# A change to a kernel

A Trainium2 kernel in raw Bass. Each change is traced through the code before it is run; then its result is given, and at the end why.

## The inputs

From the reference program:

~~~python
D_MODEL = 1024
BATCH = 1
SEQ = 512
DEPTH = 1
GRID_W = 64
CTX_LEN = 256
RET_HEADS = 4
RET_DK = 128
RET_DV = 128
RET_CHUNK = 128
GLA_HEADS = 4
GLA_DK = 64
GLA_DV = 128
GLA_RANK = 16
GLA_TAU = 16.0
GLA_CHUNK = 64
RET_WIDTH = RET_HEADS * RET_DV
GLA_WIDTH = GLA_HEADS * GLA_DV
D_MIX = RET_WIDTH + GLA_WIDTH
D_FF = 2816
N_MOD = 9
ROPE_BASE = 10000.0
EPS = 1e-6
IN_WIDTHS = (RET_HEADS * RET_DK, RET_HEADS * RET_DK, RET_WIDTH, RET_WIDTH,
             GLA_HEADS * GLA_DK, GLA_HEADS * GLA_DK, GLA_WIDTH, GLA_WIDTH, GLA_RANK, GLA_RANK)
IN_COLS = sum(IN_WIDTHS)
IN_SPLITS = tuple(int(v) for v in np.cumsum(IN_WIDTHS)[:-1])
N_ATTN_HEADS = 8
HEAD_DIM = 64
ATTN_WIDTH = N_ATTN_HEADS * HEAD_DIM
N_RG_BLOCKS = 8
RG_WIDTH = 512
RG_BLOCK = RG_WIDTH // N_RG_BLOCKS
MIX_WIDTH = ATTN_WIDTH + RG_WIDTH
IN_COLS_2 = 3 * ATTN_WIDTH + 2 * RG_WIDTH
DILATED_PATTERNS = ((128, 1), (512, 4), (2048, 16))
BAND_BLOCK = 64
ROPE_THETA = 10000.0
CONV_WIDTH = 4
RG_C = 8.0
def setup_inputs(seed=0):
    out = dict(first_inputs(seed))
    for name, value in second_inputs(seed + 1).items():
        if name != "x":
            out[name + "_2"] = value
    return out
def setup_inputs(seed=0):
    import zlib
    import numpy as np
    out = dict(_drawn_inputs(seed))
    spreads = {}
    factors = {'norm1_w': 5.843,
     'ret_norm_w': 6.61,
     'gla_norm_w': 6.976,
     'norm3_w': 6.271,
     'rg_a_b_2': 8.0,
     'rg_x_b_2': 8.0,
     'norm_cross_g_2': 8.0,
     'norm_mem_g_2': 6.988,
     'norm_mlp_g_2': 5.491}
    for name, (base, spread) in spreads.items():
        noise = np.random.default_rng([zlib.crc32(name.encode()), seed]).standard_normal(out[name].shape)
        drawn = base * np.exp(spread * noise) if base else spread * noise
        out[name] = jnp.asarray(drawn.astype(out[name].dtype))
    for name, factor in factors.items():
        out[name] = (out[name] * factor).astype(out[name].dtype)
    return out
~~~

## The kernel

This version passes the check below. Parts that the changes do not touch are left out, as marked.

~~~python
import math
from contextlib import ExitStack
import numpy as np
import concourse.bass as bass
from concourse import mybir
P = 128
D = 1024
KC = D // P
LAT, CTX = 512, 256
TOK = LAT + CTX
HALF = TOK // 2
DFF = 2816
# ... lines 13 to 15 left out
DFF2 = 4096
NMOD = 9
EPS = 1e-6
RING = 4
# ... lines 20 to 27 stand in the diff
assert sum(L1_SIZES) == FF
L1_UP = [sum(2 * g + 4 for g in L1_SIZES[:n]) for n in range(len(L1_SIZES))]
L1_DOWN = [L1_UP[n] + 2 * g for n, g in enumerate(L1_SIZES)]
PAIR0 = [sum(L1_SIZES[1:n]) for n in range(len(L1_SIZES))]
# ... lines 32 to 53 left out
N_PANELS = P_MLP + 2 * DFF2 // P
# ... lines 55 to 62 left out
N_VEC = _n
# ... lines 64 to 75 left out
DH = 64
# ... lines 77 to 79 left out
SCORE_BANKS = (0, 1, 6, 7)
# ... lines 81 to 86 left out
LR_COLS = 48
LR_ROWS = 112
# ... lines 89 to 95 left out
def build(nc, x_t, ctx_t, cond, ada_t, vecs, panels, lr_w, gate_w, decays, rope_grid, u_tab, level_masks, diag2, ident_h,
          ada_p, cond_t, mem_t, positions, rope_pp_h, window_bias, rg_w, out):
    f32, f32r, bf16, i32 = mybir.dt.float32, mybir.dt.float32r, mybir.dt.bfloat16, mybir.dt.int32
    ACT, ALU, AX = mybir.ActivationFunctionType, mybir.AluOpType, mybir.AxisListType
    ds = bass.ds
    with ExitStack() as stack:
        KB = 1024
        origin = -(-nc.sbuf_base // 64) * 64
        def at(name, cols, offset, dt=f32, rows=P):
            return nc.alloc_sbuf_tensor_at(name, [rows, cols], dt, offset=origin + offset)
        R_RAW, R_HI, R_LO, R_XL, R_XC, R_H, R_G = 0, 16 * KB, 32 * KB, 48 * KB, 64 * KB, 72 * KB, 120 * KB
        R_TMP, R_ADA, R_VEC = 168 * KB, 180 * KB, 202 * KB
        raw = at("raw", RING * PANEL, R_RAW)
        whi = at("whi", RING * PANEL, R_HI, f32r)
        wlo = at("wlo", RING * PANEL, R_LO, f32r)
        x_lat = at("x_lat", KC * LAT, R_XL)
        x_ctx = at("x_ctx", KC * CTX, R_XC)
        h_hi = at("h_hi", KC * TOK, R_H, f32r)
        h_lo = at("h_lo", KC * TOK, R_H + 24 * KB, f32r)
        g_hi = at("g_hi", KC * TOK, R_G, f32r)
        g_lo = at("g_lo", KC * TOK, R_G + 24 * KB, f32r)
        R_MORE = 207 * KB + 896
        g1_hi = at("g1_hi", 4 * TOK, R_G, f32r)
        g1_lo = at("g1_lo", 4 * TOK, R_G + 12 * KB, f32r)
        h32 = [at(f"h32_{kc}", TOK, R_G + (18 + 6 * (kc % 4) + 3 * (kc // 4)) * KB) for kc in range(KC)]
        t_hi = [at(f"t_hi{j}", 3 * HALF, R_G + 24 * KB + j * 4608, f32r) for j in range(4)]
        t_lo_at = [R_G + 42 * KB] + [R_MORE + j * 4608 for j in range(3)]
        t_lo = [at(f"t_lo{j}", 3 * HALF, t_lo_at[j], f32r) for j in range(4)]
        t32 = [at(f"t32_{j}", 3 * HALF, t_lo_at[j]) for j in range(4)]
        t4 = [at(f"t4_{e}", 2 * HALF, R_TMP + (3 + 6 * e) * KB) for e in range(2)]
        up_b = at("up_b", TOK, R_TMP)
        p7s = at("p7s", HALF, R_TMP + 6 * KB)
# ... lines 128 to 135 stand in the diff
        cond_w = at("cond_w", 32 * KC, R_TMP + 10 * KB + 128)
        ada_prod = at("ada_prod", D, R_ADA + 20 * KB, bf16)
        vec = at("vec", N_VEC, R_VEC)
# ... lines 139 to 146 stand in the diff
        ones_k = at("ones_k", P, R_VEC + 1824)
        lr_raw = at("lr_raw", KC * LR_COLS, R_VEC + 2368)
        gate_sb = [at("gate_sb_f", 256, R_VEC + 3904, rows=LR_ROWS), at("gate_sb_b", 256, R_MORE + 13824, rows=LR_ROWS)]
        ident = at("ident", P, R_VEC + 5440)
        rq = at("rq", HEADS * LAT, R_G)
        rk = at("rk", HEADS * TOK, R_G + 8 * KB)
        rg = at("rg", HEADS * LAT, R_G + 20 * KB)
        gg = at("gg", HEADS * LAT, R_G + 28 * KB)
        gf = at("gf", 2 * TOK, R_G + 36 * KB)
# ... lines 156 to 195 left out
        lsig = at("lsig", 16, R_VEC + 1568)
# ... lines 197 to 231 left out
        rg_h = at("rg_h", 2 * LAT, R_TMP)
        ps = stack.enter_context(nc.psum_tensor("ps", [P, 8 * 512], f32))
        def bank(b, n=512, c0=0):
            return ps[:, b * 512 + c0:b * 512 + c0 + n]
        sems = {}
        def sem(name):
            sems[name] = stack.enter_context(nc.semaphore(name))
            return sems[name]
        raw_ready = [sem(f"raw_ready{s}") for s in range(RING)]
# ... lines 241 to 247 stand in the diff
        condt_loaded, condt_ready, ada_mods = sem("condt_loaded"), sem("condt_ready"), sem("ada_mods")
        act_chain, dve_chain = sem("act_chain"), sem("dve_chain")
        mods_ready = sem("mods_ready")
        silu_done, up_evac, ghi_done, g_ready, down_evac = (sem(n) for n in ("silu_done", "up_evac", "ghi_done", "g_ready", "down_evac"))
        sq_ready, sum_done, stats_ready, root_ready, diag_ready, rstd_ready, xn_ready, hhi_done, h_ready = (
            sem(n) for n in ("sq_ready", "sum_done", "stats_ready", "root_ready", "diag_ready", "rstd_ready", "xn_ready", "hhi_done",
                             "h_ready"))
        out_done = sem("out_done")
        small_loaded = sem("small_loaded")
        mem_loaded, pos_loaded, win2_evac, cs_arg, cs_ready, rope2_done, bias_loaded, rg_loaded, cq_evac = (
            sem(n) for n in ("mem_loaded", "pos_loaded", "win2_evac", "cs_arg", "cs_ready", "rope2_done", "bias_loaded", "rg_loaded", "cq_evac"))
        a_scores, a_max, a_exp, a_prob, a_trans, a_copied, a_values = (
            sem(n) for n in ("a_scores", "a_max", "a_exp", "a_prob", "a_trans", "a_copied", "a_values"))
        rg_conv, rg_gates, rg_sig, rg_la, rg_exp, rg_v, rg_root, rg_hid = (
            sem(n) for n in ("rg_conv", "rg_gates", "rg_sig", "rg_la", "rg_exp", "rg_v", "rg_root", "rg_hid"))
        ls_exp, lsig_ready = sem("ls_exp"), sem("lsig_ready")
        lr_lo_done = sem("lr_lo_done")
        lr_split, lr_pe, lr_act, gate_act, gate_dve = (sem(n) for n in ("lr_split", "lr_pe", "lr_act", "gate_act", "gate_dve"))
        win_evac, rope_loaded, rope_done, u_loaded, masks_loaded = (
            sem(n) for n in ("win_evac", "rope_loaded", "rope_done", "u_loaded", "masks_loaded"))
        decay_made, exp_ready, s_ready, s_evac, pv_done = (sem(n) for n in ("decay_made", "exp_ready", "s_ready", "s_evac", "pv_done"))
        o_ready, o_copied, osq_ready, var_ready, oroot_ready, o_scaled, ohi_done, mix_ready = (
            sem(n) for n in ("o_ready", "o_copied", "osq_ready", "var_ready", "oroot_ready",
                             "o_scaled", "ohi_done", "mix_ready"))
        means_ready, rows_ready = sem("means_ready"), sem("rows_ready")
        mem_squared, mem_summed, mem_stats, mem_root, mem_inverse, mem_hi, mem_ready = (
            sem(n) for n in ("mem_squared", "mem_summed", "mem_stats", "mem_root", "mem_inverse", "mem_hi", "mem_ready"))
        lat_rows, gelu_done = sem("lat_rows"), sem("gelu_done")
        cum_ready, hdiag_ready, spread_ready = sem("cum_ready"), sem("hdiag_ready"), sem("spread_ready")
        rv_copied = sem("rv_copied")
        pair_rows = sem("pair_rows")
        last_ready = sem("last_ready")
        keys_ready = sem("keys_ready")
        h32_done, t_sums, t_rounded, t_ready, t4_rounded, t4_ready = (
            sem(n) for n in ("h32_done", "t_sums", "t_rounded", "t_ready", "t4_rounded", "t4_ready"))
        s_made, s_hi, s_lo, prod_done, seeded, x_silu, b_made, p1_made, g1_rounded, out_half = (
            sem(n) for n in ("s_made", "s_hi", "s_lo", "prod_done", "seeded", "x_silu", "b_made", "p1_made", "g1_rounded", "out_half"))
        qk_copied, v_centred = sem("qk_copied"), sem("v_centred")
        d_ready, x_ready, qk_ready, unit_ready, unit_dve, unit_act, ctx_arg, ctx_exp = (
            sem(n) for n in ("d_ready", "x_ready", "qk_ready", "unit_ready", "unit_dve", "unit_act", "ctx_arg", "ctx_exp"))
# ... lines 288 to 292 left out
        def halves(T):
            return [(0, 0, HALF), (1, HALF, HALF)] if T == TOK else [(0, 0, T)]
# ... lines 295 to 298 left out
        def apart_means():
            return ps[:, :].rearrange("p (t n) -> p t n", n=2 * 512)[:, :, 512:513].rearrange("p t o -> p (t o)")
# ... lines 301 to 308 left out
        def hidden_at(kc, token):
            return kc * TOK + token
        def vcol(name, j=0, n=1):
            return vec[:, VEC_AT[name] + j:VEC_AT[name] + j + n]
# ... lines 313 to 332 left out
        norms = [Norm(0, TOK, (sc(0), sc(1)), (md(0, 0), md(1, 0))),
                 Norm(1, TOK, (sc(2), sc(3)), (md(0, 3), md(1, 3))),
                 Norm(2, LAT, (sc(4),), (md(0, 6),)),
                 Norm(3, LAT, (vc("final_norm_w"),), None, True),
                 Norm(4, LAT, (sc(0),), None),
                 Norm(5, LAT, (vc("norm_cross_g_2"),), None),
# ... lines 339 to 393 left out
        SELF = attention_items(8, aq, ak, av, DH, LAT, 0, 0, 12)
# ... lines 395 to 414 left out
        WIN_BANK = {n: 2 * (first % RING) for n, (_, first, _) in enumerate(WIN)}
# ... lines 416 to 420 left out
        def unit_bank(u, a):
            return 4 * ((u + 1) % 2) + 2 * a
        def scores_of(a):
# ... lines 424 to 447 stand in the diff
                    sp.wait_ge(ada_used, ada_rows(k - ADA_RING + 1))
                sp.dma_start(ada_w[:, j * D:(j + 1) * D], ada_t[k]).then_inc(ada_ready[j], 16)
            def first_panel(p):
                s = p % RING
                if p >= RING:
                    sp.wait_ge(lo_done, p - RING + 1)
                    sp.dma_start(raw[:, s * PANEL:(s + 1) * PANEL], panels[p]).then_inc(raw_ready[s], 16)
# ... lines 455 to 475 left out
            with sp.Fori(P_WIN // RING, N_PANELS // RING) as i:
                for s in range(RING):
                    sp.wait_ge(lo_done, (i - 1) * RING + s + 1)
                    sp.dma_start(raw[:, s * PANEL:(s + 1) * PANEL],
                                 panels[ds(i * RING + s, 1)].rearrange("a p n -> (a p) n")).then_inc(raw_ready[s], 16)
            for kc in range(KC):
                sp.wait_ge(xn_ready, norms[7].xn0 + kc + 1)
                sp.dma_start(out[0, :, kc * LAT:(kc + 1) * LAT], x_lat[:, kc * LAT:(kc + 1) * LAT]).then_inc(out_done, 16)
            sp.wait_ge(out_done, 16 * KC)
        @block.gpsimd
        def _(pool):
            def gla_distances():
                for hp in range(2):
                    pool.wait_ge(cum_ready, hp + 1)
                    pool.wait_ge(panel_done, done(P_WOUT - 1))
                    for u in range(1, TOP + 1):
# ... lines 492 to 497 left out
                        for d in range(2):
                            c = (d if h < P else 2 + d) * LAT
                            src = cum[:, c:c + LAT].rearrange("p (n h) -> p n h", h=2 * h)
# ... lines 501 to 512 left out
            def low_operand(m, j):
# ... lines 514 to 520 left out
                else:
                    ins.then_inc(lo_done, 2)
            low_part(0, 0)
            low_part(1, 1)
            pool.wait_ge(h_ready, KC)
# ... lines 526 to 545 left out
        def _(act):
            chain = [0]
            def link(ins):
                chain[0] += 1
                ins.then_inc(act_chain, 1)
                act.wait_ge(act_chain, chain[0])
            def round_panel(s, turn, p_done=None):
                act.wait_ge(raw_ready[s], turn * 16)
                if p_done is not None:
                    act.wait_ge(panel_done, done(p_done))
                sl = slice(s * PANEL, (s + 1) * PANEL)
                act.activation(whi[:, sl], raw[:, sl], ACT.Copy).then_inc(hi_done, 1)
            def round_ahead(p0, i, c):
                q = p0 + c + 2
# ... lines 560 to 566 stand in the diff
                    act.wait_ge(sum_done, m.n * (KC - 1) + kc - 2)
                buf = act_a[:, 0:TOK] if kc == 0 else squares[kc % 2]
                for xs, n, c0, _ in m.segs():
                    ins = act.activation(buf[:, c0:c0 + n], xs[:, kc * n:(kc + 1) * n], ACT.Square)
                ins.then_inc(sq_ready, 1)
            def scaled_hi(m, kc):
                act.wait_ge(down_evac, x_final(m.n) + kc + 1)
                act.activation(split_of(m)[0][:, kc * LAT:(kc + 1) * LAT], x_lat[:, kc * LAT:(kc + 1) * LAT], ACT.Copy,
                               scale=m.A[0](kc)).then_inc(hhi_done, 1)
            def late_root(m):
                act.wait_ge(stats_ready, m.n + 1)
                act.activation(rms[:, 0:LT], bank(1, LT), ACT.Sqrt, bias=eps_t).then_inc(root_ready, 1)
            def square_both(kc):
# ... lines 580 to 584 left out
                act.activation(scaled, x, ACT.Square, scale=vcol("final_norm_w", kc)).then_inc(sq_ready, 1)
            def memory_squares():
                act.wait_ge(mem_loaded, 16)
                act.activation(mem_sq[:, :], x_ctx[:, :], ACT.Square).then_inc(mem_squared, 1)
            def memory_root():
                act.wait_ge(mem_stats, 1)
                act.activation(mem_rms[:, :], bank(7, 2), ACT.Sqrt, bias=eps_t).then_inc(mem_root, 1)
            def memory_hi():
                for kc in range(KC):
                    act.activation(h_hi[:, KC * LAT + kc * CTX:KC * LAT + (kc + 1) * CTX], x_ctx[:, kc * CTX:(kc + 1) * CTX], ACT.Copy,
                                   scale=vcol("norm_mem_g_2", kc)).then_inc(mem_hi, 1)
            def mix_root():
# ... lines 597 to 600 left out
                act.activation(r_mem[:, :], bank(5, CTX), ACT.Copy).then_inc(lat_rows, 1)
            def norm_parts(m):
                act.wait_ge(stats_ready, m.n + 1)
                act.activation(rms[:, 0:TILES], bank(4, TILES), ACT.Sqrt, bias=eps_t).then_inc(root_ready, 1)
                for j, (_, n, c0, _) in enumerate(m.segs()):
                    for kc in range(KC):
                        act.wait_ge(xn_ready, m.xn0 + j * KC + kc + 1)
                        b = (kc % 2) * TOK + c0
                        act.activation(h_hi[:, m.at(kc, c0):m.at(kc, c0) + n], prod[:, b:b + n], ACT.Identity, bias=m.B[j](kc))\
                            .then_inc(hhi_done, 1)
                    if j == 0:
# ... lines 612 to 630 stand in the diff
                    act.wait_ge(xn_ready, m.xn0 + kc + 1)
                    b = (kc % 2) * TOK
                    for j, (_, n, c0, _) in enumerate(m.segs()):
                        o = h_hi[:, m.at(kc, c0):m.at(kc, c0) + n]
                        if m.B is None:
                            ins = act.activation(o, prod[:, b + c0:b + c0 + n], ACT.Copy)
                        else:
                            ins = act.activation(o, prod[:, b + c0:b + c0 + n], ACT.Identity, bias=m.B[j](kc))
                    ins.then_inc(hhi_done, 1)
                    if m.n == 0:
# ... lines 641 to 648 stand in the diff
                f_per = RING // per_f
                def hidden(i, early=False):
                    for u in range(f_per):
# ... lines 652 to 657 left out
                        if not G["gated"]:
                            act.wait_ge(up_evac, f + 3)
                            act.activation(prod[:, b:b + T], act_a[:, b:b + T], ACT.Square)
                            act.activation(g_hi[:, ds(fo, T)], act_a[:, b:b + T], ACT.Square).then_inc(ghi_done, 1)
# ... lines 662 to 665 left out
                        src, dst = outputs(b0, T), columns_of(act_a, b, T)
                        act.activation(dst, src, ACT.Silu).then_inc(silu_done, 1)
                        act.wait_ge(up_evac, f + 3)
                        act.activation(g_hi[:, ds(fo, T)], prod[:, b:b + T], ACT.Copy).then_inc(ghi_done, 1)
                apart = G["n"] == 0 and G["layer"] == 2
# ... lines 671 to 795 left out
            def head_hi(j):
# ... lines 797 to 799 left out
                src = rg[:, j * LAT:(j + 1) * LAT]
# ... lines 801 to 813 left out
            def gate_unit(n):
# ... lines 815 to 819 left out
                for b in range(2):
                    ins = act.activation(y[:, b * HALF:(b + 1) * HALF], bank(1 + 4 * hp + 2 * b, HALF), ACT.Identity,
                                         bias=vcol(("gla_gate_b_f", "gla_gate_b_b")[d], hp))
# ... lines 823 to 954 left out
            def unit_copy(hp, u):
                for m in (-1,) if u == 2 else (MASKED, TOP - 1, TOP) if u == TOP else ():
# ... lines 957 to 963 left out
                    for a in range(2):
# ... lines 965 to 967 left out
                        elif m == MASKED:
                            c0 = a * TILES * LAT
                            dst = s_gla[:, c0:c0 + LT * (LAT + P)].rearrange("p (t i) -> p t i", t=LT)
                            src = bank(b).rearrange("p (t i) -> p t i", t=LT)
# ... lines 972 to 1065 left out
            def exponential(A, n):
# ... lines 1067 to 1072 left out
                src = row if A is SELF else bank(SCORE_BANKS[n % 4], A["keys"])
# ... lines 1074 to 1120 left out
            def cross_queries():
                for j in range(4):
                    q = P_CQ + j + 2
                    round_panel(q % RING, q // RING + 1, q - RING)
                    if j == 0:
# ... lines 1126 to 1133 stand in the diff
            act.wait_ge(condt_loaded, 16)
# ... lines 1135 to 1140 stand in the diff
            act.wait_ge(cond_loaded, 16)
            act.activation(cond_b[:, :], cond_b[:, :], ACT.Silu).then_inc(cond_ready, 1)
            first_layer()
# ... lines 1144 to 1148 left out
            act.dma_start(x_ctx[:, :], mem_t).then_inc(mem_loaded, 16)
            act.dma_start(pos_i[:, :], positions.partition_broadcast(P)).then_inc(pos_loaded, 16)
# ... lines 1151 to 1183 left out
        def _(dve):
            chain = [0]
            def link(ins):
                chain[0] += 1
                ins.then_inc(dve_chain, 1)
                dve.wait_ge(dve_chain, chain[0])
# ... lines 1190 to 1202 left out
                    link(dve.tensor_tensor(mods[:, c:c + n], mods[:, c:c + n], vcol("ada_b", parts[0] * KC, n), ALU.add))
            def norm_scale(j, row, part, w):
                link(dve.scalar_tensor_tensor(scales[:, j * KC:(j + 1) * KC], mod(row, part), 1.0, vcol(w, 0, KC), ALU.add, ALU.mult))
# ... lines 1206 to 1236 left out
            def scaled_lo(m, kc):
                dve.wait_ge(hhi_done, H_BEFORE[m.n] + kc + 1)
                hi, lo = (a[:, kc * LAT:(kc + 1) * LAT] for a in split_of(m))
                dve.scalar_tensor_tensor(lo, x_lat[:, kc * LAT:(kc + 1) * LAT], m.A[0](kc), hi.bitcast(f32), ALU.mult, ALU.subtract)\
                    .then_inc(h_ready, 1)
            def norm_parts(m):
                token_factors(m)
                dve.wait_ge(rstd_ready, m.spreads + 1)
                for j, (xs, n, c0, _) in enumerate(m.segs()):
                    for kc in range(KC + 1):
# ... lines 1247 to 1250 left out
                        if kc > 0:
# ... lines 1252 to 1256 left out
                            dve.scalar_tensor_tensor(h_lo[:, sl], prod[:, b:b + n], m.B[j](k), h_hi[:, sl].bitcast(f32), ALU.add, ALU.subtract)\
                                .then_inc(h_ready, 1)
                            dve.wait_ge(h_ready, H_BEFORE[m.n] + j * KC + k + 1)
# ... lines 1260 to 1265 left out
            def norm(m):
                if m.n:
                    token_factors(m)
                dve.wait_ge(rstd_ready, m.spreads + 1)
# ... lines 1270 to 1275 stand in the diff
                            o = xs[:, kc * n:(kc + 1) * n] if m.last else prod[:, b + c0:b + c0 + n]
                            ins = dve.scalar_tensor_tensor(o, xs[:, kc * n:(kc + 1) * n], m.A[j](kc), bank(6 + j, n),
                                                           ALU.mult, ALU.mult)
                        ins.then_inc(xn_ready, 1)
                    if kc > 0 and not m.last:
                        k = kc - 1
                        b = (k % 2) * TOK
                        dve.wait_ge(hhi_done, H_BEFORE[m.n] + k + 1)
                        dve.wait_ge(xn_ready, m.xn0 + k + 1)
                        for j, (_, n, c0, _) in enumerate(m.segs()):
                            sl = slice(m.at(k, c0), m.at(k, c0) + n)
                            src = prod[:, b + c0:b + c0 + n]
                            if m.B is None:
                                ins = dve.tensor_tensor(h_lo[:, sl], src, h_hi[:, sl].bitcast(f32), ALU.subtract)
                            else:
                                ins = dve.scalar_tensor_tensor(h_lo[:, sl], src, m.B[j](k), h_hi[:, sl].bitcast(f32),
# ... lines 1292 to 1297 stand in the diff
                dve.wait_ge(mem_squared, 1)
                dve.tensor_reduce(out=mem_sum[:, :], in_=mem_sq[:, :].rearrange("p (k n) -> p n k", k=KC), axis=AX.X, op=ALU.add)\
                    .then_inc(mem_summed, 1)
            def memory_lo():
                for kc in range(KC):
                    dve.wait_ge(mem_hi, kc + 1)
                    sl, src = slice(KC * LAT + kc * CTX, KC * LAT + (kc + 1) * CTX), x_ctx[:, kc * CTX:(kc + 1) * CTX]
                    ins = dve.scalar_tensor_tensor(h_lo[:, sl], src, vcol("norm_mem_g_2", kc), h_hi[:, sl].bitcast(f32), ALU.mult, ALU.subtract)
# ... lines 1306 to 1309 left out
            def final_rows():
                dve.wait_ge(rstd_ready, 5)
                for kc in range(KC):
                    x = x_lat[:, kc * LAT:(kc + 1) * LAT]
                    dve.scalar_tensor_tensor(x, x, vcol("final_norm_w", kc), bank(3), ALU.mult, ALU.mult).then_inc(xn_ready, 1)
            def hidden_up(G):
                T, cols = G["T"], token_cols(G["T"])
                per_f = 2 if G["gated"] else 1
                f_per = RING // per_f
                with dve.Fori(0, G["g"] // f_per) as i:
                    for u in range(f_per):
# ... lines 1321 to 1326 left out
                        if G["gated"]:
                            dve.tensor_tensor(columns_of(prod, b, T), columns_of(act_a, b, T), outputs(4 * u + 2, T), ALU.mult).then_inc(up_evac, 1)
# ... lines 1329 to 1410 left out
                link(dve.tensor_tensor(mods[:, 72 + 24:72 + 40], mods[:, 72 + 24:72 + 40], vcol("ada_b", 24, 16), ALU.add))
# ... lines 1412 to 1483 left out
            def hidden_down(G):
                T = G["T"]
# ... lines 1486 to 1555 left out
            def head_lo(j):
                dve.wait_ge(ohi_done, j + 1)
                sl = slice(j * LAT, (j + 1) * LAT)
                src = rg[:, sl] if j < HEADS else o_pair[j % 2][:, :]
# ... lines 1560 to 1658 left out
            def gla():
# ... lines 1660 to 1680 left out
                def masked(hp, u):
# ... lines 1682 to 1686 left out
                    for a in range(2):
                        c0 = a * TILES * LAT
                        dst = s_gla[:, c0:c0 + LT * (LAT + P)].rearrange("p (t i) -> p t i", t=LT)[:, :, 0:P]
                        src = bank(unit_bank(u, a)).rearrange("p (t i) -> p t i", t=LT)
# ... lines 1691 to 1877 left out
            def rg_scans(c):
# ... lines 1879 to 1889 left out
                sl = slice(c * LAT, (c + 1) * LAT)
                dve.tensor_tensor(ru[:, sl], rg_h[:, 0:LAT], ry[:, sl], ALU.mult).then_inc(rg_hid, 1)
                dve.wait_ge(rg_hid, c + 1)
            def recurrent_lo(c):
                dve.wait_ge(ohi_done, 8 + c + 1)
                sl = slice((4 + c) * LAT, (5 + c) * LAT)
                dve.tensor_tensor(o_lo[:, sl], ru[:, c * LAT:(c + 1) * LAT], o_hi[:, sl].bitcast(f32), ALU.subtract).then_inc(mix_ready, 1)
            dve.sem_inc(up_evac, 2)
# ... lines 1898 to 1917 stand in the diff
            input_projection()
            retention()
            gla()
            residual(P_WOUT, L1_OUTS, 2, norms[2])
            norm(norms[2])
# ... lines 1923 to 1960 left out
        def _(pe):
# ... lines 1962 to 1976 left out
            def first_pair(p0, banks, h_base, cols, at_=h_at, hi=h_hi, lo=h_lo, late=None):
                for c in range(2):
                    pe.wait_ge(lo_done, p0 + c + 1)
                for kc in range(KC):
                    pe.wait_ge(h_ready, h_base + kc + 1)
                    for c in range(2):
                        w = slice(c * PANEL + kc * P, c * PANEL + (kc + 1) * P)
                        for j, (wt, a) in enumerate(((whi, hi), (whi, lo), (wlo, hi))):
                            for b, c0, n in cols:
                                ins = pe.matmul(bank(banks[c] + b, n), wt[:, w], a[:, at_(kc, c0):at_(kc, c0) + n],
                                                start=kc == 0 and j == 0, stop=kc == KC - 1 and j == 2)
                        if kc == KC - 1:
                            ins.then_inc(panel_done, 1)
                    if late is not None and kc == (3 if late.n == 4 else 4):
                        late_stats(late)
            def late_stats(m):
                pe.wait_ge(sum_done, (m.n + 1) * (KC - 1))
                if m.n == 4:
                    for t in range(2 * LT):
                        src = act_a[:, t * P:(t + 1) * P] if t < LT else prod[:, TOK + (t - LT) * P:TOK + (t - LT + 1) * P]
# ... lines 1997 to 2017 left out
            def late_spread(m):
                pe.wait_ge(diag_ready, m.spreads + 1)
                for t in range(LT):
                    ins = spread(bank(3, P, t * P), t)
# ... lines 2022 to 2034 stand in the diff
                    for t in range(LT):
# ... lines 2036 to 2058 stand in the diff
                    if part:
                        pe.wait_ge(lo_done, s + 1)
                    for kc in range(KC):
                        w = slice(s * PANEL + kc * P, s * PANEL + (kc + 1) * P)
                        for j, a in enumerate(acts):
                            for b, c0, n in cols:
                                ins = pe.matmul(bank(2 * s + b, n), wt[:, w], a[:, at_(kc, c0):at_(kc, c0) + n],
                                                start=part == 0 and kc == 0 and j == 0, stop=part == 1 and kc == KC - 1)
                ins.then_inc(panel_done, 1)
            def first_product(m, j):
# ... lines 2069 to 2071 left out
                else:
                    pe.wait_ge(lo_done, p + 2)
# ... lines 2074 to 2109 left out
            def first_down(n):
# ... lines 2111 to 2118 left out
                for d in range(4):
                    pe.wait_ge(lo_done, L1_DOWN[n] + d + 1)
# ... lines 2121 to 2131 left out
                    for e in range(2):
                        for kc in range(g):
                            ins = chunk(d, e, kc)
                        if e == 0:
                            ins.then_inc(out_half, 1)
                        else:
# ... lines 2138 to 2144 stand in the diff
                    if p % 2 == 0:
                        pe.wait_ge(up_evac, p // 2 + 1)
                    panel_product(p % RING, 2 * (p % RING), h_hi, h_lo, cols, at_=hidden_at).then_inc(panel_done, 1)
                first_down(0)
# ... lines 2149 to 2152 left out
            def hidden_up(G, h_base):
                cols = halves(G["T"])
# ... lines 2155 to 2157 left out
                def panel(i, s):
# ... lines 2159 to 2162 left out
                    pe.wait_ge(lo_done, G["p_up"] + i * RING + s + 1)
                    panel_product(s, 2 * s, h_hi, h_lo, cols, at_=at_).then_inc(panel_done, 1)
# ... lines 2165 to 2176 left out
            def hidden_down(G):
                cols = halves(G["T"])
# ... lines 2179 to 2202 left out
            def gate_step(n):
                if n == 2:
                    pe.wait_ge(lr_lo_done, 1)
                    for j, (b, c0, nn) in enumerate(token_cols(TOK)):
                        for kc in range(KC):
                            if j:
                                pe.wait_ge(h_ready, H_BEFORE[1] + KC + kc + 1)
                            both = ((LR_ROWS, h_hi), (LR_COLS, h_lo))
# ... lines 2211 to 2233 left out
            def project(n, b0, last_use):
                kind, first, n_p = WIN[n]
                T = TOK if kind in ("rk", "gk") else LAT
# ... lines 2237 to 2386 left out
            def input_projection2():
# ... lines 2388 to 2391 left out
                for n, (kind, first, n_p) in enumerate(WIN2[2:], 2):
                    cols = token_cols(LAT)
# ... lines 2394 to 2529 left out
            def cross_queries():
                pe.wait_ge(down_evac, x_final(5) + 6)
                first_pair(P_CQ, (0, 2), H_BEFORE[5], token_cols(LAT), hi=c_hi, lo=c_lo, late=norms[5])
                for j in range(2, 4):
                    pe.wait_ge(lo_done, P_CQ + j + 1)
                    panel_product(j, 2 * j, c_hi, c_lo, token_cols(LAT)).then_inc(panel_done, 1)
                pe.wait_ge(cq_evac, 4)
            def cross_output():
                for c in range(RING):
                    pe.wait_ge(lo_done, P_CO + c + 1)
# ... lines 2540 to 2543 left out
            def mixed_part(c, k0, k1):
                if k0 == 0:
                    pe.wait_ge(lo_done, P_WOUT + c + 1)
# ... lines 2547 to 2553 left out
            def residual(p0, o0, a_hi, a_lo, n_k, ready, first=0):
                with pe.Fori(first, KC // RING) as i:
                    for c in range(RING):
                        pe.wait_ge(down_evac, o0 + i * RING + c + RING + 1)
                        pe.wait_ge(lo_done, p0 + i * RING + c + 1)
# ... lines 2559 to 2567 stand in the diff
            retention()
            gla()
            mixed_residual()
            norm(norms[2])
# ... lines 2572 to 2579 left out
            for c in range(1, RING):
                pe.wait_ge(lo_done, P_WOUT2 + c + 1)
# ... lines 2582 to 2613 left out
def window_tables():
# ... lines 2615 to 2619 left out
    bias = np.where(times > 0, np.log(np.maximum(times, 1)) * DH ** 0.5, -1e30)
    bias = bias.reshape(LT, P, LAT).transpose(1, 0, 2).reshape(P, LT * LAT)
    return {"rope_pp_h": pp, "window_bias": bias.astype(np.float32)}
def kernel(**inputs):
# ... lines 2624 to 2630 left out
    vecs = np.zeros((P, N_VEC), np.float32)
# ... lines 2632 to 2636 left out
    panels = np.zeros((N_PANELS, P, PANEL), np.float32)
    at = [0]
# ... lines 2639 to 2672 left out
    for c0 in range(1536, 2048, P):
# ... lines 2674 to 2678 left out
    for c0 in (2304, 2304 + P, 2048, 2048 + P, *range(3072, 3584, P)):
# ... lines 2680 to 2686 left out
    for c0 in range(1536, 2560, P):
        put(w2, 0, KC, c0)
    for c0 in (0, 512):
# ... lines 2690 to 2694 left out
    for c0 in range(0, 512, P):
# ... lines 2696 to 2714 left out
    for z in range(2):
        for g, name in enumerate(("rg_a_w_2", "rg_x_w_2")):
            for n in range(8):
                r = slice(64 * (n % 2), 64 * (n % 2) + 64)
                rg_w[r, z, g, n // 2, r] = a[name][0, z, n]
    cond = np.concatenate([a["c"][0], a["c_ctx"]])
    lr_w, gate_w = np.zeros((P, KC, LR_COLS), np.float32), np.zeros((LR_ROWS, 512), np.float32)
    for d, name in enumerate(("gla_gate_w_f", "gla_gate_w_b")):
# ... lines 2723 to 2729 stand in the diff
        "cond": cond,
        "ada_t": np.ascontiguousarray(a["ada_w"][0].T.reshape(NMOD * KC, P, D)),
        "vecs": vecs,
        "panels": panels,
        "lr_w": lr_w.reshape(P, KC * LR_COLS),
        "gate_w": gate_w,
        "decays": np.concatenate([a["ret_decay_f"][0], a["ret_decay_b"][0]]),
# ... lines 2737 to 2751 left out
~~~

## The check

Each version is built for the chip and then run in the instruction-level simulator with its race detector on. The run must end, and the outputs must be finite and agree with the reference within bounds. A version can fail by a data race, a semaphore race, a deadlock, NaN or inf, wrong values, a read of memory that it has not written, or a refusal by the build. The simulator fills memory that was never written with NaN and refuses most reads of bytes that still belong to an earlier tile. The race detector takes semaphore waits and drains, with what follows from them, as order. Queue order serves between TensorE's matmuls and transposes, except in the row-tile case below; on another engine it does not order a compute instruction's write after an earlier compute instruction's read, whatever the distance. It also counts as data races, when nothing orders them, two engines on one PSUM bank and 32-partition quadrant, reads included; two matmuls from different row tiles of one tiling mode into one bank and quadrant; and two Pool instructions in which different Q7 cores both read or both write the same 16 partitions, the cores being counted from each operand's start partition. A wait on an engine's compute instruction covers its earlier compute instructions. Most reads of SBUF or PSUM bytes last written under another tensor's name are refused, padding included.

## Change 1, to the kernel above

~~~diff
--- before.py
+++ after.py
@@ -20,8 +20,7 @@
 PANEL = KC * P
 ADA_RING = 3
 ADA_PE = 16
-ADA_COLS = ADA_PE * P
-ADA_TILES = ADA_COLS // 512
+ADA_COLS = 2 * P
 ADA_BOTH = 40
 N_FFN = sum(2 * g + KC for g in FF_GROUPS)
 L1_SIZES = (4, 4, 4, 4, 2, 4)
@@ -128,8 +127,9 @@
         s3 = at("s3", 512, R_TMP + 3 * KB)
         act_a = at("act_a", 2 * TOK, R_TMP)
         prod = at("prod", 2 * TOK, R_TMP + 6 * KB)
-        ada_f = [at(f"ada_f{kc}", ADA_COLS, R_H + 8 * kc * KB if kc < 6 else R_G + (24 + 8 * (kc - 6)) * KB) for kc in range(KC)]
-        ada_row = at("ada_row", 512, R_G + 6 * KB)
+        ada_at = (R_MORE, R_H + 6 * KB, R_H + 30 * KB, R_G + 33 * KB, R_H + 15 * KB, R_H + 39 * KB, R_G, R_G + 8 * KB)
+        ada_f = [at(f"ada_f{k}", KC * ADA_COLS, ada_at[k]) for k in range(KC)]
+        ada_row = [at(f"ada_row{b}", ADA_COLS, R_G + (16 + b) * KB) for b in range(2)]
         ada_w = at("ada_w", ADA_RING * D, R_ADA)
         cond_b = at("cond_b", 2 * D, R_ADA + 12 * KB)
         cond_s = at("cond_s", 2 * KC, R_TMP + 10 * KB)
@@ -139,8 +139,8 @@
         mods = at("mods", 2 * NMOD * KC, R_VEC + 800)
         scales = at("scales", 5 * KC, R_VEC + 1408)
         gates = at("gates", 4 * KC, R_VEC + 1664)
-        eps_zero = at("eps_zero", 2, R_VEC + 1792)
-        eps_t, zero_t = eps_zero[:, 0:1], eps_zero[:, 1:2]
+        eps_zero = at("eps_zero", 4, R_VEC + 1792)
+        eps_t, zero_t, row_sel = eps_zero[:, 0:1], eps_zero[:, 1:2], eps_zero[:, 2:4]
         head_rms = at("head_rms", 2 * LT, R_VEC + 2336)
         rms = at("rms", LT + TILES, R_VEC + 5952)
         v_sum = at("v_sum", TILES * HEADS, R_VEC + 4992)
@@ -241,7 +241,9 @@
         hi_done, lo_done, panel_done = sem("hi_done"), sem("lo_done"), sem("panel_done")
         ada_ready = [sem(f"ada_ready{s}") for s in range(ADA_RING)]
         ada_used = sem("ada_used")
-        x_loaded, vec_loaded, cond_loaded, consts = sem("x_loaded"), sem("vec_loaded"), sem("cond_loaded"), sem("consts")
+        x_loaded = [sem("x_loaded0"), sem("x_loaded1")]
+        vec_loaded, cond_loaded, consts = sem("vec_loaded"), sem("cond_loaded"), sem("consts")
+        first_loaded, sel_ready = sem("first_loaded"), sem("sel_ready")
         cond_ready = sem("cond_ready")
         ada_loaded = [sem(f"ada_loaded{kc}") for kc in range(KC)]
         ada_rows_done, ada_copied = sem("ada_rows_done"), sem("ada_copied")
@@ -424,24 +426,23 @@
             return s_gla[:, a * TILES * LAT:(a + 1) * TILES * LAT].rearrange("p (j i) -> p j i", j=TILES)
         @block.sync
         def _(sp):
-            sp.dma_start(x_lat[:, :], x_t).then_inc(x_loaded, 16)
-            sp.dma_start(x_ctx[:, :], ctx_t).then_inc(x_loaded, 16)
-            sp.dma_start(vec[:, :], vecs).then_inc(vec_loaded, 16)
-            sp.dma_start(cond_s[:, :], cond_t).then_inc(condt_loaded, 16)
-            sp.dma_start(lsig[:, 0:8], decays.partition_broadcast(P)).then_inc(small_loaded, 16)
+            for e in range(2):
+                h = slice(e * KC // 2 * LAT, (e + 1) * KC // 2 * LAT)
+                sp.dma_start(x_lat[:, h], x_t[:, h]).then_inc(x_loaded[e], 16)
+                h = slice(e * KC // 2 * CTX, (e + 1) * KC // 2 * CTX)
+                sp.dma_start(x_ctx[:, h], ctx_t[:, h]).then_inc(x_loaded[e], 16)
+            for k in range(KC):
+                sp.dma_start(ada_f[k][:, :], ada_p[k]).then_inc(ada_loaded[k], 16)
+                if k == 1:
+                    for s in range(2):
+                        sp.dma_start(raw[:, s * PANEL:(s + 1) * PANEL], panels[s]).then_inc(raw_ready[s], 16)
+            for s in range(2, RING):
+                sp.dma_start(raw[:, s * PANEL:(s + 1) * PANEL], panels[s]).then_inc(raw_ready[s], 16)
+            sp.dma_start(cond_b[:, :], cond.partition_broadcast(P)).then_inc(cond_loaded, 16)
             sp.dma_start(lr_raw[:, :], lr_w).then_inc(small_loaded, 16)
             for d in range(2):
                 sp.dma_start(gate_sb[d][:, :], gate_w[:, d * 256:(d + 1) * 256]).then_inc(small_loaded, 16)
-            sp.dma_start(ident[:, :], ident_h).then_inc(small_loaded, 16)
             sp.dma_start(rope_pp[:, :], rope_pp_h).then_inc(small_loaded, 16)
-            for kc in range(KC):
-                if kc == KC - 2:
-                    for s in range(2):
-                        sp.dma_start(raw[:, s * PANEL:(s + 1) * PANEL], panels[s]).then_inc(raw_ready[s], 16)
-                sp.dma_start(ada_f[kc][:, :], ada_p[kc]).then_inc(ada_loaded[kc], 16)
-            for s in range(2, RING):
-                sp.dma_start(raw[:, s * PANEL:(s + 1) * PANEL], panels[s]).then_inc(raw_ready[s], 16)
-            sp.dma_start(cond_b[:, :], cond.partition_broadcast(P)).then_inc(cond_loaded, 16)
             def ada_load(k):
                 j = (k - ADA_PE) % ADA_RING
                 if k >= ADA_PE + ADA_RING:
@@ -560,7 +561,7 @@
                 round_panel(q % RING, i + (q // RING + 1), i * RING + (q - RING))
             def square(m, kc):
                 if m.n == 0:
-                    act.wait_ge(x_loaded, 32)
+                    act.wait_ge(x_loaded[kc // (KC // 2)], 32)
                 else:
                     act.wait_ge(down_evac, x_final(m.n) + kc + 1)
                 if kc >= 3:
@@ -612,19 +613,19 @@
                         round_panel((P_WIN + 3) % RING, (P_WIN + 3) // RING + 1, P_WIN - 1)
                         split_gates()
             def split_gates():
-                act.wait_ge(small_loaded, 96)
+                act.wait_ge(small_loaded, 64)
                 raw_parts = lr_raw[:, :].rearrange("p (k c) -> p k c", c=LR_COLS)
                 act.activation(lr_parts[:, :, LR_COLS:64], raw_parts[:, :, 16:32], ACT.Copy)
                 act.activation(lr_parts[:, :, 0:LR_COLS], raw_parts, ACT.Copy).then_inc(lr_split, 1)
             def norm(m):
                 act.wait_ge(stats_ready, m.n + 1)
-                means = apart_means() if m.apart else bank(4, m.T // P)
+                means = apart_means() if m.apart else bank(5, m.T // P, 64)
                 act.activation(rms[:, 0:m.T // P], means, ACT.Sqrt, bias=eps_t).then_inc(root_ready, 1)
                 if m.n == 0:
+                    modulation_row(0)
+                    modulation_row(1)
                     round_panel(0, 1)
                     round_panel(1, 1)
-                    act.wait_ge(ada_rows_done, 1)
-                    act.activation(ada_row[:, :], bank(5), ACT.Copy).then_inc(ada_copied, 1)
                 if m.last:
                     return
                 for kc in range(KC):
@@ -641,8 +642,14 @@
                         for j, (_, n, c0, _) in enumerate(m.segs()):
                             ins = act.activation(h32[kc][:, c0:c0 + n], prod[:, b + c0:b + c0 + n], ACT.Identity, bias=m.B[j](kc))
                         ins.then_inc(h32_done, 1)
-                    if m.n == 0 and kc in (3, 4):
-                        round_panel(kc - 1, 1)
+                    if m.n == 0 and kc + 2 < KC:
+                        modulation_row(kc + 2)
+                if m.n == 0:
+                    round_panel(2, 1)
+                    round_panel(3, 1)
+            def modulation_row(k):
+                act.wait_ge(ada_rows_done, k + 1)
+                act.activation(ada_row[k % 2][:, :], bank(4, ADA_COLS, k % 2 * ADA_COLS), ACT.Copy).then_inc(ada_copied, 1)
             def hidden_up(G):
                 T, cols = G["T"], token_cols(G["T"])
                 per_f = 2 if G["gated"] else 1
@@ -1126,8 +1133,13 @@
                         late_root(norms[5])
                     act.wait_ge(panel_done, done(P_CQ + j))
                     act.activation(aq[:, j * LAT:(j + 1) * LAT], bank(2 * j), ACT.Copy).then_inc(cq_evac, 1)
+            act.dma_start(cond_s[:, :], cond_t).then_inc(condt_loaded, 16)
+            act.dma_start(vec[:, :], vecs).then_inc(vec_loaded, 16)
+            act.dma_start(lsig[:, 0:8], decays.partition_broadcast(P)).then_inc(first_loaded, 16)
+            act.dma_start(ident[:, :], ident_h).then_inc(first_loaded, 16)
+            act.preload_act_table_set("exp_and_others")
             act.wait_ge(vec_loaded, 16)
-            act.wait_ge(small_loaded, 96)
+            act.wait_ge(first_loaded, 32)
             link(act.activation(lsig[:, 8:16], vcol("rg_lambda_2", 0, 8), ACT.Copy))
             link(act.activation(ls_tmp[:, 0:16], lsig[:, :], ACT.Abs))
             act.activation(ls_tmp[:, 0:16], ls_tmp[:, 0:16], ACT.Exp, scale=-1.0).then_inc(ls_exp, 1)
@@ -1135,6 +1147,7 @@
             act.wait_ge(consts, 4)
             act.activation(cond_w[:, :].rearrange("p (k c) -> p k c", c=32)[:, :, 0:2], cond_s[:, :].rearrange("p (k r) -> p k r", r=2),
                            ACT.Silu).then_inc(condt_ready, 1)
+            act.preload_act_table_set("sqrt_and_others")
             for kc in range(KC):
                 square(norms[0], kc)
             norm(norms[0])
@@ -1270,6 +1283,8 @@
                 for kc in range(KC + 1):
                     if kc < KC:
                         b = (kc % 2) * TOK
+                        if m.n == 0:
+                            modulation(kc)
                         if m.n == 0 and kc >= 2:
                             dve.wait_ge(h32_done, kc - 1)
                         for j, (xs, n, c0, _) in enumerate(m.segs()):
@@ -1292,6 +1307,13 @@
                                                                ALU.add, ALU.subtract)
                         ins.then_inc(h_ready, 1)
                         dve.wait_ge(h_ready, H_BEFORE[m.n] + k + 1)
+            def modulation(k):
+                both = mods[:, :].rearrange("p (r m) -> p r m", r=2)
+                bias = vcol("ada_b", 0, 2 * KC)[:, k:k + KC + 1:KC].rearrange("p (o q) -> p o q", o=1).broadcast_to([P, 2, 2])
+                dve.wait_ge(ada_mods, k + 1)
+                link(dve.tensor_tensor(both[:, :, k:k + KC + 1:KC], bank(5, 4, 4 * k).rearrange("p (q r) -> p r q", r=2), bias, ALU.add))
+                link(dve.scalar_tensor_tensor(scales[:, 0:2 * KC].rearrange("p (j c) -> p j c", j=2)[:, :, k], both[:, :, KC + k], 1.0,
+                                              vcol("norm1_w", k).broadcast_to([P, 2]), ALU.add, ALU.mult))
             def mix_weights():
                 dve.tensor_tensor(scales[:, 0:KC], vcol("final_norm_w", 0, KC), vcol("norm_mix_g_2", 0, KC), ALU.mult)
             def memory_sums():
@@ -1898,20 +1920,14 @@
             dve.sem_inc(g_ready, 2)
             dve.sem_inc(down_evac, KC)
             dve.wait_ge(vec_loaded, 16)
-            dve.wait_ge(small_loaded, 96)
+            dve.wait_ge(first_loaded, 32)
+            dve.tensor_reduce(out=row_sel, in_=ident[:, :].rearrange("p (j c) -> p c j", c=32)[:, 0:2, :], axis=AX.X, op=ALU.add)\
+                .then_inc(sel_ready, 1)
             log_sigmoids()
             dve.sem_inc(ada_used, 2 * ADA_PE)
             for kc in range(1, KC):
                 add_squares(norms[0], kc)
             token_factors(norms[0])
-            dve.wait_ge(ada_mods, 1)
-            for r in range(2):
-                c = r * NMOD * KC
-                src = bank(4).rearrange("p (q j x) -> p j q x", q=4, j=ADA_TILES)[:, :, :, r]
-                link(dve.tensor_tensor(mods[:, c:c + ADA_PE].rearrange("p (j q) -> p j q", q=4), src,
-                                       vcol("ada_b", 0, ADA_PE).rearrange("p (j q) -> p j q", q=4), ALU.add))
-            norm_scale(0, 0, 1, "norm1_w")
-            norm_scale(1, 1, 1, "norm1_w")
             norm(norms[0])
             first_layer()
             norm_parts(norms[1])
@@ -2022,13 +2038,10 @@
                 ins.then_inc(rstd_ready, 1)
             def spread(out, c):
                 return pe.transpose(out, rms[:, c:c + 1].broadcast_to([P, P]), ident[:, :])
-            def norm(m):
-                if m.n == 0:
-                    pe.wait_ge(consts, 3)
-                    pe.wait_ge(small_loaded, 96)
+            def norm_means(m):
                 pe.wait_ge(sum_done, (m.n + 1) * (KC - 1))
                 for t in range(m.T // P):
-                    out = bank(2 * t + 1, 1) if m.apart else bank(4, 1, t)
+                    out = bank(2 * t + 1, 1) if m.apart else bank(5, 1, 64 + t) if m.n == 0 else bank(4, 1, t)
                     ins = pe.matmul(out, act_a[:, t * P:(t + 1) * P], ones_k[:, 0:1], start=True, stop=not m.apart)
                 if m.apart:
                     pe.wait_ge(sq_ready, (m.n + 1) * KC)
@@ -2036,23 +2049,53 @@
                         ins = pe.matmul(bank(2 * t + 1, 1), squares[(KC - 1) % 2][:, t * P:(t + 1) * P], ones_k[:, 0:1],
                                         start=False, stop=True)
                 ins.then_inc(stats_ready, 1)
+            def norm_spread(m):
                 pe.wait_ge(diag_ready, m.spreads + 1)
                 for t in range(m.T // P):
                     ins = spread(bank(6 + t // LT, P, t % LT * P), t)
                 ins.then_inc(rstd_ready, 1)
-            def first_modulation(k0, k1):
+            def norm(m):
+                norm_means(m)
+                norm_spread(m)
+            def modulation_rows(k):
+                pe.wait_ge(ada_loaded[k], 16)
+                for kc in range(KC):
+                    j = kc % 4
+                    ins = pe.matmul(ps[32 * j:32 * j + 32, 4 * 512 + k % 2 * ADA_COLS:4 * 512 + (k % 2 + 1) * ADA_COLS], cond_w[:, kc * 32:(kc + 1) * 32],
+                                    ada_f[k][:, kc * ADA_COLS:(kc + 1) * ADA_COLS], start=kc < 4, stop=kc >= 4)
+                ins.then_inc(ada_rows_done, 1)
+            def modulation_columns(k):
+                pe.wait_ge(ada_copied, k + 1)
+                for q in range(2):
+                    ins = pe.matmul(bank(5, 2, 4 * k + 2 * q), ada_row[k % 2][:, q * P:(q + 1) * P], row_sel, start=True, stop=True)
+                ins.then_inc(ada_mods, 1)
+            def head():
+                pe.wait_ge(consts, 4)
                 pe.wait_ge(condt_ready, 1)
-                for kc in range(k0, k1):
-                    pe.wait_ge(ada_loaded[kc], 16)
-                    for j in range(ADA_TILES):
-                        ins = pe.matmul(ps[32 * j:32 * j + 32, 5 * 512:6 * 512], cond_w[:, kc * 32:(kc + 1) * 32],
-                                        ada_f[kc][:, j * 512:(j + 1) * 512], start=kc == 0, stop=kc == KC - 1)
-                if k1 == KC:
-                    ins.then_inc(ada_rows_done, 1)
-                    pe.wait_ge(ada_copied, 1)
-                    for q in range(4):
-                        ins = pe.transpose(bank(4, P, q * P), ada_row[:, q * P:(q + 1) * P], ident[:, :])
-                    ins.then_inc(ada_mods, 1)
+                modulation_rows(0)
+                norm_means(norms[0])
+                pe.wait_ge(first_loaded, 32)
+                norm_spread(norms[0])
+                pe.wait_ge(sel_ready, 1)
+                modulation_columns(0)
+                modulation_rows(1)
+                modulation_columns(1)
+                for kc in range(KC):
+                    if kc + 2 < KC:
+                        modulation_rows(kc + 2)
+                    for c in range(2):
+                        if kc == 0:
+                            pe.wait_ge(lo_done, c + 1)
+                        pe.wait_ge(h_ready, kc + 1)
+                        w = slice(c * PANEL + kc * P, c * PANEL + (kc + 1) * P)
+                        for j, (wt, a) in enumerate(((whi, h_hi), (whi, h_lo), (wlo, h_hi))):
+                            for b, c0, n in halves(TOK):
+                                ins = pe.matmul(bank(2 * c + b, n), wt[:, w], a[:, hidden_at(kc, c0):hidden_at(kc, c0) + n],
+                                                start=kc == 0 and j == 0, stop=kc == KC - 1 and j == 2)
+                        if kc == KC - 1:
+                            ins.then_inc(panel_done, 1)
+                        if c == 0 and kc + 2 < KC:
+                            modulation_columns(kc + 2)
             def rounded_first(s, cols, at_):
                 pe.wait_ge(hi_done, s + 1)
                 for part, (wt, acts) in enumerate(((whi, (h_hi, h_lo)), (wlo, (h_hi,)))):
@@ -2138,7 +2181,6 @@
                             ins.then_inc(panel_done, 1)
             def first_layer():
                 cols = halves(TOK)
-                first_pair(0, (0, 2), 0, cols, hidden_at)
                 rounded_first(2, cols, hidden_at)
                 for p in range(3, L1_DOWN[0]):
                     pe.wait_ge(lo_done, p + 1)
@@ -2559,9 +2601,7 @@
                         panel_product(c, 2 * c, a_hi, a_lo, token_cols(LAT), n_k=n_k, ready=ready if c == 0 else None,
                                       at_=merged_at).then_inc(panel_done, 1)
             pe.sem_inc(panel_done, RING)
-            first_modulation(0, KC // 2)
-            norm(norms[0])
-            first_modulation(KC // 2, KC)
+            head()
             first_layer()
             norm(norms[1])
             input_projection()
@@ -2723,7 +2763,8 @@
         lr_w[:, :, 32 * d:32 * d + 16] = w[:, 3584 + 16 * d:3600 + 16 * d].reshape(KC, P, 16).transpose(1, 0, 2)
         for r in (32 * d, 64 + 32 * d):
             gate_w[r:r + 16, 256 * d:256 * d + 256] = a[name][0]
-    ada_p = np.ascontiguousarray(a["ada_w"][0][:, :ADA_COLS].reshape(KC, P, ADA_COLS))
+    ada_p = a["ada_w"][0][:, :ADA_PE * P].reshape(KC, P, 2, KC, P).transpose(3, 1, 0, 2, 4)
+    ada_p = np.ascontiguousarray(ada_p).reshape(KC, P, KC * ADA_COLS)
     arrays = {
         "x_t": feature_major(a["x"][0]),
         "ctx_t": feature_major(a["ctx"][0]),
~~~

### Trace

1. The diff in order:
- `ADA_COLS` becomes 256; `ADA_TILES` goes.
- `ada_f` becomes eight 8 KiB buffers; `ada_row` becomes two 1 KiB buffers.
- `eps_zero` has 4 columns; 2:4 are `row_sel`.
- `x_loaded` is split in two; `first_loaded` and `sel_ready` are new.
- The SP load order changes, and `small_loaded` now totals 64. cond_s, vec, lsig and ident load from ACT.
- ACT: `square` waits on one half, means come from bank 5 column 64 for norm 0, `modulation_row(k)` copies bank 4, and panels 2 and 3 round last.
- DVE: `row_sel` reduce, and `modulation(k)` reading bank 5 in `norm`.
- PE: `norm` is split; `head()` interleaves rows in bank 4, columns in bank 5 and products in banks 0 to 3.
- Host: `ada_p` is re-blocked.

2. Host layout and arithmetic. `reshape(KC, P, 2, KC, P).transpose(3, 1, 0, 2, 4)` gives [k, p, kc, q, n], so `ada_f[k]` at kc*256 holds output chunks k and KC+k. In `modulation_rows`, `start=kc < 4, stop=kc >= 4` with `j = kc % 4` gives quadrant j the pair kc=j, j+4. Each quadrant starts once, and the quadrants are different column tiles with the full 128-row contraction. The partial sums stand on partitions 32j+r.

3. `row_sel` sums ident columns 32j+c over j, so it is 1 at p=32j+c. The matmul with `ada_row` as stationary sums the four partial rows. Output columns are 4k+2q+r. DVE views them as `"p (q r) -> p r q"`, adds the bias at k and k+8, and scales with `both[:, :, KC + k]`. Shapes are [P,2,2] and [P,2]. The values agree. `eps_zero` ends at 1792+16=1808, below `ones_k` at 1824. `sel_ready` precedes the PE read.

4. Does `ada_f` collide with h? Buffer 1 is R_H+6..14 KiB; `h_hi` chunk 2 starts at 6 KiB. It is written after `xn_ready` 3, hence after `modulation(2)` and ada_mods 3, when rows 0..2 are read. Buffer 2 (R_H+30) meets `h_lo` chunk 2 after the same point. Buffer 4 (R_H+15) meets chunk 5 after ada_mods 6. Buffer 5 (R_H+39) meets `h_lo` chunk 5, and rows(5) is then finished. Buffer 3 (R_G+33..41) meets h32_3 at 36 KiB after ada_mods 4. h32_2 ends at 33 KiB. Buffers 6 and 7 end at R_G+16 KiB, `ada_row` at 18 KiB, where h32_0 starts. Buffer 0 takes R_MORE..+8 KiB, below gate_sb_b at +13824. All of these close.

5. Bank 4 and `ada_row`. Can PE write rows(k+1) while ACT copies row k? PE runs rows(0), columns(0) behind `pe.wait_ge(ada_copied, 1)`, then rows(1), then columns(1) behind ada_copied 2, then rows(2). In the middle, rows(5) follows columns(4), which waited for 5 copies. Closed by `pe.wait_ge(ada_copied, k + 1)`. `ada_row[0]` is rewritten for k=2 after ada_rows_done 3, which covers columns(0).

6. Bank 5: means at 64..69. ACT's square root reads them before root_ready. The PE's `norm_spread` waits `diag_ready`. The lines of `token_factors` are left out, but the diagonal values it produces come from `rms`, so columns(0) follows that read.

7. Bank 5 between DVE and PE in the loop. For kc=0, PE waits `h_ready` 1 and then issues columns(2). DVE raises h_ready 1 in its iteration 1, after `modulation(1)`. For kc=3, h_ready 4 follows `modulation(4)`, ahead of columns(5). For kc=5, h_ready 6 covers `modulation(6)` before columns(7). `rounded_first(2)` writes banks 4 and 5 after h_ready 8, which covers `modulation(7)`. The loop closes.

8. The pair before the loop: what orders `modulation(0)` against columns(1)? PE raises ada_mods to 1 at columns(0), then issues rows(1) and waits only:
- `pe.wait_ge(ada_loaded[1], 16)`, from a DMA;
- `pe.wait_ge(ada_copied, 2)`, from ACT's `modulation_row(1)`.

ACT calls `modulation_row(0)` and `modulation_row(1)` directly after root_ready, waiting only for ada_rows_done 1 and 2. No DVE step after ada_mods 1 is in that chain. The earlier DVE links (diag_ready, sel_ready) come before DVE's `dve.wait_ge(ada_mods, 1)`.

9. DVE after ada_mods 1 reads `bank(5, 4, 0)` on 128 partitions. PE columns(1) writes `bank(5, 2, 4)` and `bank(5, 2, 6)` on 128 partitions: other columns, same bank, all four quadrants. DVE's next report to PE is h_ready 1, waited only in the kc loop, after columns(1). In the other direction columns(1) does not precede the read either, since the read needs only ada_mods 1. The Trainium skill's PSUM page says different columns of one bank and quadrant still collide, and that guarding goes by bank and quadrant. The likely spacing, eight fp32 matmuls and a copy, is no semaphore. This pair is unordered.

10. Deadlock? ACT's `modulation_row(kc+2)` needs rows(kc+2), issued after PE's trip kc-1 with h_ready kc. That needs DVE iteration kc and ada_mods kc+1, given two trips earlier. At the first trip, rows(2) needs only columns(1). At the last, kc=7 has no rows and waits h_ready 8. DVE's `h32_done` wait at kc is kc-1, from ACT trip kc-2. The panel roundings 2 and 3 have no earlier PE consumer. No cycle appears.

11. Loads. `square` waits 32 per half, two DMAs each. `split_gates` waits 64: lr_w, two gates, rope_pp. `first_loaded` 32 covers lsig and ident, waited for by ACT, DVE and PE. Each x half lands before its chunks are squared. Other readers in left-out lines cannot be judged.

12. Weighing. Values, buffer reuse and progress hold. The one fault is the bank 5 read of `modulation(0)` against the writes of `modulation_columns(1)`, with no semaphore path either way. A checker working by semaphore order would meet it on every schedule. The forecast is a data race on a PSUM bank.

Verdict before the run: it fails with a data race (chance of passing: 13 in 100).

### Result

The version failed with a data race.

~~~text
PsumBankConflict: PSUM bank conflict (core 0): PE WRITE(ps) and the earlier DVE READ(ps) both use PSUM bank 5, partitions 0-31, and nothing orders them: the earlier instruction is DVE instruction #34 and engine PE is only synchronized with DVE instructions through #33.
Prior Instruction I-3883 : DVE TensorTensor wait:S[ada_mods]>=1 out=[dt.float32@mods_103_set:[[144, 128], [72, 2], [8, 2]]] in=[dt.float32@ps_set+2560:[[4096, 128], [1, 2], [2, 2]], dt.float32@vec_102_set+72:[[200, 128], [0, 2], [8, 2]]] op=AluOpType.add  update:S[dve_chain]++1
Current Instruction I-7491 :  PE Matmult wait:S[ada_copied]>=2 out=[dt.float32@ps_set+2564:[[4096, 128], [1, 2]]] in=[dt.float32@eps_zero_106_set+2:[[4, 128], [1, 2]], dt.float32@ada_row1_96_set:[[256, 128], [1, 128]]] start_tensor_calc=True stop_tensor_calc=True tile_size=(128, 128) tile_position=(0, 0) 
~~~

## Trying a fix

Steps 7 to 9 hold: step 8 names this unordered pair. The read of `ps_set+2560` is `modulation(0)`, DVE instruction #34, waiting for `ada_mods` 1. The write at 2564 is `modulation_columns(1)`, waiting for `ada_copied` 2. PE is synchronized only through #33, so a DVE report made after #34 is needed.

~~~diff
--- before.py
+++ after.py
@@ -2080,4 +2080,5 @@
                 modulation_columns(0)
                 modulation_rows(1)
+                pe.wait_ge(xn_ready, norms[0].xn0 + 1)
                 modulation_columns(1)
                 for kc in range(KC):
~~~

DVE raises `xn_ready` for chunk 0 after the linked bank 5 read of `modulation(0)`, so the write now follows it. That trip needs only `ada_mods` 1 and `rstd_ready`, both raised earlier by PE, and `modulation_rows(1)` stands before the wait, so no cycle forms. Later columns already follow `h_ready`. ACT waits on the same count. The risk left is a second fault in a left-out reader of a moved load, or in scratch that the new buffers overlap. Chance of passing: 82 in 100.

The patched version failed with a data race.

~~~text
RaceCondition: Single-core race (core 0)
WRITE(prod_86) without proper synchronization with prior op READ(cond_w_100) which is PE instruction #33, but this WRITE is only synchronized with PE instructions through #32.
Prior Instruction I-7495 :  PE Matmult wait:S[ada_loaded2]>=16 out=[dt.float32@ps_set+2048:[[4096, 32], [1, 256]]] in=[dt.float32@ada_f2_89_set:[[2048, 128], [1, 256]], dt.float32@cond_w_100_set:[[256, 128], [1, 32]]] start_tensor_calc=True stop_tensor_calc=False tile_size=(128, 32) tile_position=(0, 0) 
[cut]
~~~

### A second try, on top of the first

The first fault is gone, and another that it hid now shows: the bank 5 pair is no longer reported. The printed part, cut at the end, sets a write of `prod` against PE instruction #33, which reads `cond_w` for `modulation_rows(2)`. `prod` spans R_TMP+6 KiB to +12 KiB, and `cond_w` stands 128 bytes past R_TMP+10 KiB for 1 KiB, inside its odd half. DVE writes that half at `kc` 1 after `ada_mods` 2, while `head()` reads `cond_w` up to `modulation_rows(7)`. Before the change, all rows were made before `norm`. A wait would end the interleaving, so `cond_w` needs bytes that stay free until row 7. The 2 KiB of `ada_prod` serve: its use, likely products with `cond_b`, should follow the head. `cond_s` is read before this and may stay.

~~~diff
--- before.py
+++ after.py
@@ -134,5 +134,5 @@
         cond_b = at("cond_b", 2 * D, R_ADA + 12 * KB)
         cond_s = at("cond_s", 2 * KC, R_TMP + 10 * KB)
-        cond_w = at("cond_w", 32 * KC, R_TMP + 10 * KB + 128)
+        cond_w = at("cond_w", 32 * KC, R_ADA + 20 * KB)
         ada_prod = at("ada_prod", D, R_ADA + 20 * KB, bf16)
         vec = at("vec", N_VEC, R_VEC)
~~~

`cond_w` takes 1 KiB at R_ADA+20 KiB, past `cond_b`, which ends there, and below R_VEC at +22 KiB. DVE passes `ada_mods` 8 in `norm(norms[0])` before `first_layer()`, and ACT raises `cond_ready` only after copying row 7, so either covers the last read. The risk is a left-out tensor on those bytes, an earlier use of `ada_prod`, or a third fault hidden behind this one. Chance of passing: 77 in 100.

The patched version passed the check.

The pass confirms both repairs together; nothing was run on a chip. They cure the faults. The `xn_ready` wait covers more than the read: it also holds the second columns, and row 2 behind them, until chunk 0 is scaled, so that overlap is given up. The place for `cond_w` rested on a guess at left-out uses of `ada_prod`. "all rows were made before `norm`" is true of DVE's `norm`; PE made half of the products for them after its own.

## Why change 1 failed

The Trainium skill's PSUM page gives the first rule: two engines on one bank and 32-partition quadrant need ordering, even on different columns. The older code read bank 4 in two DVE instructions, both after all four transposes, and PE wrote that bank next only behind `h_ready`.

A chip is exposed too: the PSUM page gives an error and wrong data when such accesses coincide; whether they would here was not run.

The second fault has its own rule: bytes that two buffers share may be rewritten only after the last read of the older one. In the older code DVE waited for `ada_mods` before its `norm`, and PE raised it after the last read of `cond_w`.

The trace in hindsight. The forecast was right, and steps 8 and 9 reached the reported pair by the true cause. Step 12 is false in "Values, buffer reuse and progress hold" and "The one fault": the second run found `cond_w` inside the odd half of `prod`. Row 2 was unordered against DVE's write at kc=1, and rows 3 to 7 follow it by way of `h_ready` 1, so they would read overwritten weights. Step 4 checked only `ada_f` and `ada_row`. The patched version lacks this second fault, since `cond_w` is moved. Steps 6 and 11 rest partly on left-out lines.

To carry over. When a one-shot stage becomes interleaved with a loop, recheck every operand it keeps reading against the loop's scratch buffers, and require that semaphores, directly or through another engine, order each PSUM read before another engine's next write to that bank and quadrant, other columns included.
